# A change to a kernel

A Trainium2 kernel in raw Bass. Each change is traced through the code before it is run; then its result is given, and at the end why.

## The inputs

From the reference program:

~~~python
D_MODEL = 1024
BATCH = 1
SEQ = 256
DEPTH = 2
HEAD_DIM = 64
A_HEADS = D_MODEL // 256
B_HEADS = D_MODEL // 256
C_HEADS = D_MODEL // 128
A_WIDTH = A_HEADS * HEAD_DIM
B_WIDTH = B_HEADS * HEAD_DIM
C_WIDTH = C_HEADS * HEAD_DIM
D_MIX = A_WIDTH + B_WIDTH + C_WIDTH
CHUNK = 128
LN_EPS = 1e-5
RW_DECAY_LORA = 64
RW_A_LORA = 64
RW_GATE_LORA = 128
GN_EPS = 64e-5
C_KV_GROUPS = 2
C_Q_PER_GROUP = C_HEADS // C_KV_GROUPS
C_KV_WIDTH = C_KV_GROUPS * HEAD_DIM
CMP_BLOCK = 32
CMP_STRIDE = 16
CMP_HIDDEN = 2 * HEAD_DIM
SLC_BLOCK = 64
SLC_TOPK = 16
WINDOW = 512
Q_BLOCK = 128
NEG_INF = -1e30
FORCE = 1e4
ROPE_THETA = 500000.0
ROPE_DIM = HEAD_DIM // 4
D_FF = 2816
N_EXPERTS = 8
TOP_K = 2
PLE_DIM = 256
RMS_EPS = 1e-6
N_DENSE = (DEPTH + 1) // 2
N_MOE = DEPTH // 2
A_SIZES = (A_WIDTH, A_WIDTH)
B_SIZES = (B_WIDTH, B_WIDTH, B_WIDTH, RW_DECAY_LORA, RW_A_LORA, RW_GATE_LORA)
C_SIZES = (C_WIDTH,) + (C_KV_WIDTH,) * 6 + (3 * C_HEADS,)
A_COLS = 2 * A_WIDTH
N_MIXERS = 4
def setup_inputs(seed=0):
    out = dict(first_inputs(seed))
    for name, value in second_inputs(seed + 1).items():
        if name != "x":
            out[name + "_2"] = value
    return out
def setup_inputs(seed=0):
    import zlib
    import numpy as np
    out = dict(_drawn_inputs(seed))
    spreads = {}
    factors = {'router_b': 2.801,
     'ada_b_2': 3.617,
     'fox_fb_2': 28.376,
     'pool_scale_2': 3.31,
     'ret_gn_g_2': 3.85,
     'conv_b_2': 8.0,
     'conv_ln_g_2': 3.672,
     'conv_ln_b_2': 42.986}
    for name, (base, spread) in spreads.items():
        noise = np.random.default_rng([zlib.crc32(name.encode()), seed]).standard_normal(out[name].shape)
        drawn = base * np.exp(spread * noise) if base else spread * noise
        out[name] = __import__('jax').numpy.asarray(drawn.astype(out[name].dtype))
    for name, factor in factors.items():
        out[name] = (out[name] * factor).astype(out[name].dtype)
    return out
~~~

## The kernel

This version passes the check below. Parts that the changes do not touch are left out, as marked.

~~~python
import contextlib
import math
import numpy as np
import concourse.bass as bass
from concourse import mybir
from concourse.mybir import EngineType
F32 = mybir.dt.float32
I32 = mybir.dt.int32
ALU = mybir.AluOpType
ACT = mybir.ActivationFunctionType
AXX = mybir.AxisListType.X
WORKERS = (EngineType.PE, EngineType.Activation, EngineType.DVE)
P = 128
SEQ, D = 256, 1024
NT = SEQ // P
KD = D // P
HD = 64
FF = 2816
FB = FF // P
NE = 8
SLOT = 3072
ADA_TILES = 16
NSLOT = 11
NWALK = 4
COLS = SLOT // KD
DIN1, DIN2 = 2840, 2564
NEG = -1e30
# ... lines 28 to 33 stand in the diff
    def __init__(self, nc):
        self.nc, self.counting, self.sems, self.value = nc, True, {}, {}
    def sem(self, key):
        if key not in self.sems:
            self.sems[key] = self.nc.alloc_semaphore(key)
        return self.sems[key]
class Queue:
    def __init__(self, book, q, name, ordered):
        self.book, self.q, self.name, self.ordered = book, q, name, ordered
        self.again()
    def again(self):
        self.count, self.met, self.before, self.key = {}, {}, None, f"start_{self.name}"
        self.ins, self.unsignalled = None, False
    def part(self, stage):
        self.close()
        self.key = f"{stage}_{self.name}"
    def until(self, sem, value):
        if self.met.get(sem, 0) < value:
            self.met[sem] = value
            if not self.book.counting:
                self.q.wait_ge(self.book.sem(sem), value)
    def wait_ge(self, *signals):
        self.close()
        if not self.book.counting:
            for s in signals:
                self.until(*self.book.value[s])
# ... lines 60 to 69 left out
    def then_inc(self, signal):
        assert self.unsignalled
        self.unsignalled = False
        n = self.count[self.key] = self.count.get(self.key, 0) + 1
        if not self.book.counting:
            self.ins.then_inc(self.book.sem(self.key), 1)
            assert signal is None or self.book.value[signal] == (self.key, n), signal
        elif signal is not None:
            assert signal not in self.book.value, signal
            self.book.value[signal] = (self.key, n)
        self.before = (self.key, n)
    def load(self, dst, src, into, signal):
        self.close()
        key = f"landed_{into}"
        n = self.count[key] = self.count.get(key, 0) + 16
        if self.book.counting:
            self.book.value[signal] = (key, n)
        else:
            self.q.dma_start(dst, src).then_inc(self.book.sem(key), 16)
    def apart(self):
        self.close()
        self.met, self.before = {}, None
class Carve:
    def __init__(self, mem, at=0):
        self.mem, self.at, self.size = mem, at, mem.shape[1]
    def __call__(self, *dims):
        n = math.prod(dims)
        ap = self.mem[:, self.at:self.at + n]
        self.at += n
        assert self.at <= self.size, (self.at, self.size)
        if len(dims) == 2:
            ap = ap.rearrange("p (a b) -> p a b", a=dims[0])
        elif len(dims) == 3:
            ap = ap.rearrange("p (a b c) -> p a b c", a=dims[0], b=dims[1])
        elif len(dims) == 4:
            ap = ap.rearrange("p (a b c d) -> p a b c d", a=dims[0], b=dims[1], c=dims[2])
        return ap
def spread(ap, axis, n):
    ap = ap.unsqueeze(axis)
    shape = list(ap.shape)
    shape[axis] = n
    return ap.to_broadcast(shape)
def fields(table, at=0):
    out = {}
    for name, width in table:
# ... lines 115 to 117 left out
def const_arrays():
# ... lines 119 to 121 left out
    both, one, two = {}, {}, {}
    both["ident"] = (s == t)
    both["tri"] = (s <= t)
    diag = np.where(t <= s, 0.0, NEG)
    both["causal"] = np.concatenate([diag, np.zeros((P, P)), diag], 1)
# ... lines 127 to 132 stand in the diff
    one["tri64"] = (s <= t) & same
    one["shift"] = (t == s + 1)
    one["carry"] = (s == P - 1) & (t == 0)
# ... lines 136 to 158 left out
def const_places():
    both, one, two = const_arrays()
    places, shared = fields([(k, v.shape[1]) for k, v in both.items()])
# ... lines 162 to 172 left out
def build(nc, d):
    V, S, T, G = nc.vector, nc.scalar, nc.tensor, nc.gpsimd
    book = Book(nc)
    pe, dve, act = Queue(book, T, "pe", False), Queue(book, V, "dve", True), Queue(book, S, "act", True)
    sp, pool = Queue(book, nc.sync, "sp", False), Queue(book, G, "pool", False)
    queues = (pe, dve, act, sp, pool)
    def sb(name, n, dt=F32):
        return nc.alloc_sbuf_tensor(name, [P, n], dt)[:, :]
    places, shared_width, width1, width2 = const_places()
    h = sb("residual", NT * D).rearrange("p (i n) -> p i n", i=NT)
    xn_flat = sb("natural", NT * D)
    xn = xn_flat.rearrange("p (i n) -> p i n", i=NT)
    xt_flat = sb("transposed", KD * SEQ)
    xt = xt_flat.rearrange("p (k t) -> p k t", k=KD)
    zbuf = sb("z", NT * DIN1)
    cst = sb("constants", max(width1, width2))
# ... lines 189 to 191 left out
    gates_flat = sb("gates2", 2 * D)
    gates2 = gates_flat.rearrange("p (g n) -> p g n", g=2)
    cols = sb("layer_cols", 2 * 96).rearrange("p (l n) -> p l n", l=2)
# ... lines 195 to 201 stand in the diff
    cact, gains = mods[:, 112:112 + KD], mods[:, 96:112]
    z1 = zbuf[:, 0:NT * DIN1].rearrange("p (i n) -> p i n", i=NT)
# ... lines 204 to 211 left out
    def C(name):
        at, n = places[name]
        return cst[:, at:at + n]
    def stats(n):
        return stat[:, 64 + 48 * n:112 + 48 * n]
    def column(l, name):
        at, n = col_at[name]
        return cols[:, l, at:at + n]
    def slot(n):
        return ring[:, n, :]
# ... lines 222 to 228 left out
        at, n = small1[name]
        return slot(SMALL_SLOT)[:, at:at + n]
    def r1(name):
        at, n = rows1[name]
        return slot(ROWS_SLOT)[:, at:at + n]
    def s2(name):
        at, n = small2[name]
        return slot(SMALL2_SLOT)[:, at:at + n]
    def mm(out, stationary, moving, start=True, stop=True):
        return pe(T.matmul, out, stationary, moving, start=start, stop=stop)
    def turn(b, col, src):
        return pe(T.transpose, ps[:, b, col:col + P], src, C("ident"))
    def bank(b, **split):
        return ps[:, b, :].rearrange(f"p ({' '.join(split)} t) -> p {' '.join(split)} t", **split)
# ... lines 243 to 268 left out
            dve(V.tensor_scalar, diag[:, i, :], C("ident"), stat[:, i:i + 1], None, ALU.mult).then_inc(f"{s}.diag{i}")
# ... lines 270 to 351 left out
    def dve_add_residual(i, q, src):
        dve(V.tensor_tensor, h[:, i, q * 512:(q + 1) * 512], h[:, i, q * 512:(q + 1) * 512], src, ALU.add)
# ... lines 354 to 392 left out
        _, a, k, _ = rope_buffers(e)
# ... lines 394 to 398 left out
        _, _, k, _ = rope_buffers(e)
# ... lines 400 to 403 left out
        _, _, k, _ = rope_buffers(e)
# ... lines 405 to 540 left out
        for at in (ZC + 768, ZC + 1024):
# ... lines 542 to 558 left out
        act(S.copy, at_kT, bank(6, a=2)).then_inc(f"at.kT{l}")
# ... lines 560 to 577 left out
        src = bank(6 + i, a=4)
        lo = 1 if i == 0 else 0
# ... lines 580 to 663 left out
        act(S.copy, at_pct, bank(6, a=4)).then_inc(f"at.pct{l}")
# ... lines 665 to 688 left out
        n, per, _, _ = at_scores(ty, i)
# ... lines 690 to 699 left out
        n, per, _, s8g = at_scores(ty, i)
# ... lines 701 to 741 left out
        b, at = 2 + (2 * c + i) % 3, slice(512 * c, 512 * c + 512)
# ... lines 743 to 751 left out
        b, at = 2 + (2 * c + i) % 3, slice(512 * c, 512 * c + 512)
# ... lines 753 to 773 left out
        act(S.copy, rw_loT, bank(2, c=2)).then_inc(f"rw.loT{l}")
# ... lines 775 to 835 left out
        act(S.activation, rw_wn, cum, ACT.Exp, scale=-1.0)
# ... lines 837 to 848 left out
    RW_TURNS = [("kp", rw_kp, rw_pr[:, :, :, 0, :], 2), ("kq", rw_kq, rw_qT.rearrange("p a (i t) -> p a i t", i=NT), 3),
# ... lines 850 to 852 left out
        name, src, _, b = RW_TURNS[e]
# ... lines 854 to 866 left out
        name, _, dst, b = RW_TURNS[e]
        act.wait_ge(f"rw.turn{name}{l}")
        act(S.copy, dst, bank(b, a=2, i=NT)).then_inc(f"rw.{name}T{l}")
# ... lines 870 to 875 left out
        for n, src in enumerate((rw_qT, rw_hT)):
# ... lines 877 to 892 left out
        dve(V.tensor_tensor, rw_invT, spread(C("ident"), 1, 8), rw_lev, ALU.subtract).then_inc(f"rw.first{l}")
# ... lines 894 to 994 left out
        act(S.copy, rw_gT, bank(2, a=2)).then_inc(f"rw.gT{l}")
# ... lines 996 to 1086 left out
    fw = Carve(zbuf)
# ... lines 1088 to 1097 left out
        for half in range(2):
# ... lines 1099 to 1151 left out
        for part in range(2):
            act.load(ada_half[n % 2][part], d["ada"][ada][n][:, part * HALF_W:(part + 1) * HALF_W], f"ada{n % 2}", f"{s}.ada{n}")
    def dve_ada_sum(s, n):
        dve.part("ada")
        dve.wait_ge(f"{s}.ada{n}")
        if n:
            dve.wait_ge(f"{s}.up{n + 2}")
        for k in range(KD):
            row = ada_half[n % 2][k // 4].rearrange("p (k n) -> p k n", k=4)[:, k % 4, :]
# ... lines 1161 to 1177 left out
    def sp_ff(s, tiles, first, slot_free):
        for j in range(FB):
            if j < NSLOT:
                sp.wait_ge(*slot_free[j])
# ... lines 1182 to 1196 stand in the diff
        pe.then_inc("route.logits")
        pe.wait_ge("route.selected")
        mm(ps[:, 5, 0:NE], C("tri"), ro_sel[:, 0, :])
        mm(ps[:, 5, NE:2 * NE], C("tri"), ro_sel[:, 1, :], True, False)
        mm(ps[:, 5, NE:2 * NE], C("ones"), ro_sel[:, 0, :], False, True)
# ... lines 1202 to 1455 stand in the diff
        V.wait_ge(book.sem("all_added"), 4)
        V.memset(stat[:, 8:9], 0.0).then_inc(book.sem("moe_end_dve"), 1)
# ... lines 1458 to 1462 left out
    def pe_ple(l):
# ... lines 1464 to 1466 left out
        for n in range(6):
            c, i, at, width = ple_columns(n)
# ... lines 1469 to 1471 left out
            if c == 0:
                pe.wait_ge(f"{s}.xt{i}")
# ... lines 1474 to 1481 left out
            pe.then_inc(f"{s}.up{n}")
    def act_ple(l):
        s = f"ple{l}"
        act.part("ple")
        for n in range(6):
            _, i, _, width = ple_columns(n)
# ... lines 1488 to 1490 left out
            act(S.activation, pl_sg[:, i, 0:width], ps[:, 4 + n % 2, 0:width], ACT.Sigmoid).then_inc(f"{s}.sig{n}")
    def dve_ple(l):
        s = f"ple{l}"
        dve.part("ple")
        for n in range(6):
            _, i, at, width = ple_columns(n)
            dve.wait_ge(f"{s}.sig{n}", f"{s}.up{n}")
            dve(V.tensor_tensor, pl_sg[:, i, 0:width], pl_sg[:, i, 0:width], ps[:, 6 + n % 2, 0:width], ALU.mult).then_inc(f"{s}.mul{n}")
            dve(V.tensor_tensor, h[:, i, at:at + width], h[:, i, at:at + width], pl_sg[:, i, 0:width], ALU.add).then_inc(f"{s}.add{n}")
# ... lines 1500 to 1513 left out
        for e, (at, name) in enumerate(((8, "g_mix"), (32, "g_ffn"))):
# ... lines 1515 to 1520 left out
        for g, at in enumerate((16, 40)):
# ... lines 1522 to 1582 left out
        dve(V.tensor_copy, cf_y, bank(2, i=2)).then_inc(f"cf.y{l}")
# ... lines 1584 to 1611 left out
        src = bank(3 + which, a=2, i=NT)
# ... lines 1613 to 1625 left out
        act(S.activation, fx_e1, fx_e1, ACT.Exp, scale=-1.0).then_inc(f"fx.exp{l}")
# ... lines 1627 to 1667 left out
        n, _ = fx_scores(i)
# ... lines 1669 to 1724 left out
        act(S.copy, po_dT, bank(5, a=2)).then_inc(f"po.dT{l}")
# ... lines 1726 to 1751 left out
        at = 1540 + 256 * which
# ... lines 1753 to 1791 left out
        dve(V.tensor_copy, re_o, bank(6, i=2))
# ... lines 1793 to 1818 left out
    def dve_residual(s, after, which=None):
# ... lines 1820 to 2097 left out
    def slots_after_mixers1(l):
        done = (*outs1(l), "rope.ready1")
        return [(f"mix{l}.out11",), (f"mix{l}.used1",), (f"rw.out{l}",), (*outs1(l), f"at.blocks{l}")] + [done] * 7
# ... lines 2101 to 2216 left out
    def sp_mixers2(l, free):
# ... lines 2218 to 2222 left out
        sp.wait_ge(*free[SMALL2_SLOT])
# ... lines 2224 to 2226 left out
        for t in range(3):
            sp.wait_ge(*free[t])
# ... lines 2229 to 2237 left out
    def dve_final(s, parts, out, signal):
        dve.wait_ge(f"{s}.gain")
        for i in range(NT):
# ... lines 2241 to 2244 left out
            for q in range(2):
                at = slice(q * 512, (q + 1) * 512)
                dve(V.scalar_tensor_tensor, out=out[:, i, at], in0=h[:, i, at], scalar=stat[:, i:i + 1],
                    in1=slot(FINAL_SLOT)[:, at], op0=ALU.mult, op1=ALU.mult).then_inc(f"{signal}{i}{q}")
    def sp_final(s, n, free):
        sp.wait_ge(free)
        sp.load(slot(FINAL_SLOT)[:, 0:D], d["g_final"][n:n + 1].to_broadcast([P, D]), f"slot{FINAL_SLOT}", f"{s}.gain")
    def sp_program():
# ... lines 2253 to 2256 left out
        after = [(f"ffn0.down{NSLOT + n}",) for n in range(NSLOT - 1)] + [("ffn0.out11",)]
        sp_ple(0, after)
        sp_mixers1(1, [("ple0.up5",), ("ple0.gate1",), ("ple0.gate3",), ("ple0.gate5",)])
# ... lines 2260 to 2266 stand in the diff
        sp_ff("ffnb0", d["ffn2"], 0, slots_after_mixers2(0))
        after = [(f"ffnb0.down{NSLOT + n}",) for n in range(NSLOT - 1)] + [("ffnb0.out11",)]
        sp_mixers2(1, after)
# ... lines 2270 to 2275 left out
    def pe_first():
# ... lines 2277 to 2283 left out
        pe.wait_ge("route.most")
    def pe_second():
        pe.wait_ge("moe.done")
# ... lines 2287 to 2291 left out
    def act_first():
# ... lines 2293 to 2299 left out
        act.wait_ge("route.most")
    def act_second():
        act.wait_ge("moe.done")
# ... lines 2303 to 2309 left out
    def dve_first():
        dve(V.memset, stat[:, 13:14], 1.0).then_inc("one")
        dve_mixers1(0)
        dve.wait_ge("c.silu")
        dve_ff("ffn0", 0)
        dve_residual("ffn0", "ple0")
        dve_norm("ple0")
        dve_scale_xt("ple0", column(0, "g_ple"))
# ... lines 2318 to 2323 stand in the diff
        dve_norm("ple1")
        dve_scale_xt("ple1", column(1, "g_ple"))
        dve_ple(1)
# ... lines 2327 to 2337 left out
    def gathered():
# ... lines 2339 to 2348 left out
    for counting in (True, False):
        book.counting = counting
        for q in queues:
            q.again()
        first()
        apart()
        if counting:
            gathered()
        else:
            most = nc.values_load(most_i[0:1, 0:1], engines=WORKERS, min_val=0, max_val=SEQ)
            with nc.If(most <= P):
                gathered()
                apart()
            with nc.Else():
                everywhere()
# ... lines 2364 to 2366 left out
def column_tiles(w, cols=COLS):
    L, _, n = w.shape
# ... lines 2369 to 2374 left out
def row_tiles(w):
    L = w.shape[0]
    out = np.zeros((L, 3, P, 3, D), np.float32)
    blocks = w.reshape(L, KD, P, D)
# ... lines 2379 to 2381 left out
def ffn_tiles(w1, w3, w2):
    E = w1.shape[0]
    out = np.empty((E, FB, P, 3, D), np.float32)
    for e, w in enumerate((w1, w3)):
# ... lines 2386 to 2391 stand in the diff
    return np.concatenate([np.asarray(values[n], np.float32).reshape(2, P, w) for n, w in table], axis=2)
def pack_rows(table, values):
    return np.concatenate([values[n].reshape(2, w) for n, w in table], axis=1)
def lay_out(a):
    both, one, two = const_arrays()
# ... lines 2397 to 2399 left out
    gates = w_in[:, :, zc + 1280:].reshape(2, D, 2, 4, 3).transpose(0, 1, 4, 3, 2).reshape(2, D, 24)
# ... lines 2401 to 2433 left out
    return {
        "const1": np.concatenate(list(both.values()) + list(one.values()), 1), "const2": np.concatenate(list(two.values()), 1),
        "x": a["x"].reshape(NT, P, D).transpose(1, 0, 2),
        "pos": np.concatenate([tokens(a["positions"]), tokens(a["positions_2"])], 1),
# ... lines 2438 to 2444 stand in the diff
        "ffn2": ffn_tiles(a["ffn_w1_2"], a["ffn_w3_2"], a["ffn_w2_2"]),
    }
def kernel(**inputs):
# ... lines 2448 to 2461 left out
~~~

## The check

Each version is built for the chip and then run in the instruction-level simulator with its race detector on. The run must end, and the outputs must be finite and agree with the reference within bounds. A version can fail by a data race, a semaphore race, a deadlock, NaN or inf, wrong values, a read of memory that it has not written, or a refusal by the build. The simulator fills memory that was never written with NaN and refuses most reads of bytes that still belong to an earlier tile. The race detector takes semaphore waits and drains, with what follows from them, as order. Queue order serves between TensorE's matmuls and transposes, except in the row-tile case below; on another engine it does not order a compute instruction's write after an earlier compute instruction's read, whatever the distance. It also counts as data races, when nothing orders them, two engines on one PSUM bank and 32-partition quadrant, reads included; two matmuls from different row tiles of one tiling mode into one bank and quadrant; and two Pool instructions in which different Q7 cores both read or both write the same 16 partitions, the cores being counted from each operand's start partition. A wait on an engine's compute instruction covers its earlier compute instructions. Most reads of SBUF or PSUM bytes last written under another tensor's name are refused, padding included.

## Change 1, to the kernel above

~~~diff
--- before.py
+++ after.py
@@ -28,6 +28,7 @@
 NCMP = (SEQ - 32) // 16 + 1
 POOLW = (2, 4, 8, 16)
 CONVW = 31
+RANK_AT = (None, 5, 0, 6, 1, 2, 3, 4)
 TILES1 = -(-DIN1 // COLS)
 TILES2 = -(-DIN2 // COLS)
 class Book:
@@ -127,6 +128,8 @@
     both["ones"] = np.ones((P, P))
     both["before"] = np.broadcast_to((np.arange(8)[None, :] < np.arange(8)[:, None]).reshape(1, 64), (P, 64))
     both["slots"] = np.broadcast_to(np.arange(P)[None, :], (P, P))
+    both["ranks"] = np.broadcast_to(np.array(RANK_AT[1:])[None], (P, NE - 1))
+    both["room"] = np.broadcast_to(np.array([(0, 32, 32, 32, 32, 64, 64)[r] for r in RANK_AT[1:]])[None], (P, NE - 1))
     both["inv1"] = np.broadcast_to((1.0 / (f(500000.0) ** (np.arange(0, 16, 2, dtype=f) / f(16)))).astype(f)[None], (P, 8))
     both["inv2"] = np.broadcast_to((f(10000.0) ** (-np.arange(32, dtype=f) / f(32))).astype(f)[None], (P, 32))
     same = (s // 64 == t // 64)
@@ -195,7 +198,8 @@
     mods = sb("modulation", 2 * 48 + 16 + KD)
     posi = nc.alloc_sbuf_tensor("posi", [P, 2 * NT], I32)[:, :]
     most_i = nc.alloc_sbuf_tensor("most_tokens", [P, 1], I32)[:, :]
-    route_mem = sb("routing", 3 * NT * NE + 2 * NT * (NE + 1))
+    order_i = nc.alloc_sbuf_tensor("order", [P, NE], I32)[:, :]
+    route_mem = sb("routing", 5 * NT * NE)
     ring = nc.alloc_sbuf_tensor("ring", [P, NSLOT, SLOT], F32)[:, :, :]
     work = ring.rearrange("p s n -> p (s n)")[:, NWALK * SLOT:]
     ps = nc.alloc_psum_tensor("ps", [P, 8, 512], F32)[:, :, :]
@@ -1182,15 +1186,59 @@
             else:
                 sp.wait_ge(f"{s}.down{j - NSLOT}")
             sp.load(slot(j % NSLOT), tiles[first + j], f"slot{j % NSLOT}", f"{s}.block{j}")
+    NPIECE, RING_PIECES = FB // 2, 5
+    PIECE_HOME = [1, 2, 3, 4, 0]
+    CAP = [P if rank is None else (P, 96, 96, 96, 96, 64, 64)[rank] for rank in RANK_AT]
+    pieces = ring.rearrange("p s n -> p (s n)")[:, 0:RING_PIECES * 2 * SLOT].rearrange("p (s n) -> p s n", s=RING_PIECES)
+    def piece(n):
+        return pieces[:, PIECE_HOME[n % RING_PIECES], :]
+    def piece_up(n, half, k, block, blocks):
+        at = 2 * D * half + 2 * P * k + (block % 2) * P
+        return piece(n)[:, at:at + blocks * P]
+    def piece_down(n, block, q):
+        at = 4 * D + (block % 2) * D + q * 512
+        return piece(n)[:, at:at + 512]
+    def wave_jobs(cap):
+        if cap == P:
+            return [[(0, P, 0, 2 * p, 2)] for p in range(NPIECE)]
+        if cap == 64:
+            waves = [[(64 * g, 64, 0, 4 * w + 2 * g, 2) for g in range(2)] for w in range(NPIECE // 2)]
+            return waves + [[(64 * g, 64, 0, FB - 2 + g, 1) for g in range(2)]]
+        jobs = [[(t, 2 * p, 2) for p in range(4 * s, 4 * s + 4) for t in range(3)] for s in range(2)]
+        jobs.append([(t, b, 1) for b in range(16, FB) for t in range(3)])
+        return [[(32 * g, 32, 32 * t, b, n) for g, (t, b, n) in enumerate(part[w:w + 4])] for part in jobs for w in range(0, len(part), 4)]
+    WAVES, FIRST_WAVE = [], []
+    for e in range(NE):
+        FIRST_WAVE.append(len(WAVES))
+        WAVES += [(e, w, jobs) for w, jobs in enumerate(wave_jobs(CAP[e]))]
+    HOME, PIECE_WAVES = {}, [set() for _ in range(NE * NPIECE)]
+    for g, (e, _, jobs) in enumerate(WAVES):
+        for row, width, token, block, n in jobs:
+            PIECE_WAVES[e * NPIECE + block // 2].add(g)
+            for b in range(n):
+                HOME[e, token, block + b] = (g, b, row, width)
+    LAST_USE = [max(n for n in range(NE * NPIECE) if g in PIECE_WAVES[n]) for g in range(len(WAVES))]
+    def wave_shape(g):
+        jobs = WAVES[g][2]
+        return jobs[-1][0] + jobs[-1][1], jobs[0][4]
     lw = Carve(route_mem)
-    ro_L, ro_ex, ro_sel, ro_pos, ro_gate = lw(NT, NE), lw(NT, NE), lw(NT, NE), lw(NE + 1, NT), lw(NE + 1, NT)
-    ww = Carve(zbuf)
-    ro_gt, ro_eq = ww(NE, NE), ww(NE, NE)
+    ro_L, ro_ex, ro_sel = lw(NT, NE), lw(NT, NE), lw(NT, NE)
+    ro_pos, ro_gate = lw(NE, NT), lw(NE, NT)
+    mw = Carve(zbuf)
+    mo_hidT, mo_hid, mo_silu = mw(4, 2, P), mw(2, 2 * P), mw(2, 2 * P)
+    mo_pickg, mo_gT, mo_y, mo_pick = mw(NT, 3, P), mw(NT, 3, P), mw(3, 512), mw(NT, P)
+    mw = Carve(slot(NSLOT - 1))
+    mo_xg = mw(2, KD * P)
+    ro_pv, ro_gt, ro_eq = mw(NT, NE), mw(NE * NE), mw(NE * NE)
+    ro_cnt, ro_rank, ro_idx = mw(NE), mw(NE), mw(NE)
+    ro_one, ro_tmp = mw(NE - 1, NE - 1), mw(NE - 1, NE - 1)
     ro_sm = stat[:, 48:48 + NT]
+    def expert_tokens(e, k):
+        return mo_xg[:, e % 2, k * CAP[e]:(k + 1) * CAP[e]]
     def pe_route():
         pe.part("route")
         router = column(1, "router").rearrange("p (k e) -> p k e", k=KD)
-        pe.wait_ge("ffn1.xt1", "ffn1.natural")
+        pe.wait_ge("ffn1.xt1")
         for i in range(NT):
             for k in range(KD):
                 mm(ps[:, 4, NE * i:NE * i + NE], xt[:, k, i * P:(i + 1) * P], router[:, k, :], k == 0, k == KD - 1)
@@ -1202,254 +1250,346 @@
         mm(ps[:, 5, 2 * NE:3 * NE], C("ones"), ro_sel[:, 0, :], True, False)
         mm(ps[:, 5, 2 * NE:3 * NE], C("ones"), ro_sel[:, 1, :], False, True)
         pe.then_inc("route.counts")
+        pe_mo_gather(0)
+    def dve_beats(out, x, n):
+        other, own = spread(x, 1, n), spread(x, 2, n)
+        gt, eq = (a[:, 0:n * n].rearrange("p (e j) -> p e j", e=n) for a in (ro_gt, ro_eq))
+        dve(V.tensor_tensor, gt, other, own, ALU.is_gt)
+        dve(V.tensor_tensor, eq, other, own, ALU.is_equal)
+        dve(V.tensor_tensor, eq, eq, C("before").rearrange("p (e j) -> p e j", e=NE)[:, 0:n, 0:n], ALU.mult)
+        dve(V.tensor_tensor, gt, gt, eq, ALU.add)
+        dve(V.tensor_reduce, out, gt, AXX, ALU.add)
     def dve_route():
         dve.part("route")
         dve.wait_ge("route.logits")
         dve(V.tensor_tensor, ro_L, ps[:, 4, 0:NT * NE].rearrange("p (i e) -> p i e", i=NT), spread(column(1, "rb"), 1, NT), ALU.add)
         for i in range(NT):
-            other, own = spread(ro_L[:, i, :], 1, NE), spread(ro_L[:, i, :], 2, NE)
-            dve(V.tensor_tensor, ro_gt, other, own, ALU.is_gt)
-            dve(V.tensor_tensor, ro_eq, other, own, ALU.is_equal)
-            dve(V.tensor_tensor, ro_eq, ro_eq, C("before").rearrange("p (e j) -> p e j", e=NE), ALU.mult)
-            dve(V.tensor_tensor, ro_gt, ro_gt, ro_eq, ALU.add)
-            dve(V.tensor_reduce, ro_sel[:, i, :], ro_gt, AXX, ALU.add)
+            dve_beats(ro_sel[:, i, :], ro_L[:, i, :], NE)
         dve(V.tensor_scalar, ro_sel, ro_sel, 1.5, None, ALU.is_lt).then_inc("route.selected")
         dve(V.tensor_reduce, ro_sm, ro_L, AXX, ALU.max)
         dve(V.tensor_tensor, ro_ex, ro_L, spread(ro_sm, 2, NE), ALU.subtract).then_inc("route.shifted")
+        dve.wait_ge("route.counts")
+        dve(V.tensor_tensor, ro_pv, ps[:, 5, 0:2 * NE].rearrange("p (i e) -> p i e", i=NT), ro_sel, ALU.mult)
+        dve(V.tensor_scalar, ro_pv, ro_pv, -1.0, None, ALU.add)
+        dve(V.tensor_copy, ro_cnt, ps[:, 5, 2 * NE:3 * NE])
+        dve(V.tensor_copy, ro_pos[:, 0, :], ro_pv[:, :, 0])
+        dve_mo_select(0)
+    def dve_order():
+        n = NE - 1
+        dve.part("route")
+        dve_beats(ro_rank[:, 0:n], ro_cnt[:, 1:NE], n)
+        dve(V.tensor_tensor, ro_one, spread(ro_rank[:, 0:n], 1, n), spread(C("ranks"), 2, n), ALU.is_equal)
+        dve(V.tensor_tensor, ro_tmp, ro_one, spread(C("slots")[:, 1:NE], 1, n), ALU.mult)
+        dve(V.tensor_reduce, ro_idx[:, 0:n], ro_tmp, AXX, ALU.add)
+        dve(V.tensor_scalar, ro_idx[:, 0:n], ro_idx[:, 0:n], float(NPIECE), None, ALU.mult)
+        dve(V.tensor_copy, order_i[:, 0:n], ro_idx[:, 0:n])
+        dve(V.tensor_tensor, ro_tmp, ro_one, spread(ro_cnt[:, 1:NE], 1, n), ALU.mult)
+        dve(V.tensor_reduce, ro_idx[:, 0:n], ro_tmp, AXX, ALU.add)
+        dve(V.tensor_tensor, ro_cnt[:, 1:NE], ro_idx[:, 0:n], C("room"), ALU.add)
+        dve(V.tensor_reduce, ro_sm[:, 0:1], ro_cnt, AXX, ALU.max)
+        dve(V.tensor_copy, most_i, ro_sm[:, 0:1]).then_inc("route.most")
+        for i in range(NT):
+            dve(V.tensor_tensor, ro_tmp, ro_one, spread(ro_pv[:, i, 1:NE], 1, n), ALU.mult)
+            dve(V.tensor_reduce, ro_pos[:, 1:NE, i], ro_tmp, AXX, ALU.add)
+        dve_mo_xg(0)
+        dve.part("route")
         dve.wait_ge("route.exp")
         dve(V.tensor_tensor, ro_ex, ro_ex, ro_sel, ALU.mult)
         dve(V.tensor_reduce, ro_sm, ro_ex, AXX, ALU.add)
         dve(V.reciprocal, ro_sm, ro_sm)
         dve(V.tensor_tensor, ro_ex, ro_ex, spread(ro_sm, 2, NE), ALU.mult)
-        dve(V.memset, ro_pos, -1.0)
-        dve(V.memset, ro_gate, 0.0)
-        dve(V.tensor_copy, ro_gate.rearrange("p e i -> p i e")[:, :, 0:NE], ro_ex)
-        pv = ro_pos.rearrange("p e i -> p i e")[:, :, 0:NE]
-        dve.wait_ge("route.counts")
-        dve(V.tensor_tensor, pv, ps[:, 5, 0:2 * NE].rearrange("p (i e) -> p i e", i=NT), ro_sel, ALU.mult)
-        dve(V.tensor_scalar, pv, pv, -1.0, None, ALU.add)
-        dve(V.tensor_reduce, ro_sm[:, 0:1], ps[:, 5, 2 * NE:3 * NE], AXX, ALU.max)
-        dve(V.tensor_copy, most_i, ro_sm[:, 0:1]).then_inc("route.most")
+        dve(V.tensor_copy, ro_gate[:, 0, :], ro_ex[:, :, 0])
+        for i in range(NT):
+            dve(V.tensor_tensor, ro_tmp, ro_one, spread(ro_ex[:, i, 1:NE], 1, n), ALU.mult)
+            dve(V.tensor_reduce, ro_gate[:, 1:NE, i], ro_tmp, AXX, ALU.add)
+        dve.then_inc("route.gates")
     def act_route():
         act.part("route")
         act.wait_ge("route.shifted")
         act(S.activation, ro_ex, ro_ex, ACT.Exp).then_inc("route.exp")
     def sp_moe():
-        for n in range(NE * FB):
-            if n < NSLOT:
-                sp.wait_ge(*slots_after_mixers1(1)[n])
-            else:
-                sp.until("moe_freed", n + 1 - NSLOT)
-            sp.load(slot(n % NSLOT), d["moe"][n], f"slot{n % NSLOT}", f"moe.block{n}")
-    fw = Carve(zbuf)
-    mo_xg, mo_y = fw(KD, P), fw(D)
-    mo_pick, mo_pickg, mo_gT, mo_silu, mo_hid = fw(NT, P), fw(NT, P), fw(NT, P), fw(2, P), fw(2, P)
+        free = slots_after_mixers1(1)
+        order = [None] * NE
+        for n in range(NE * NPIECE):
+            e, p = divmod(n, NPIECE)
+            if n < RING_PIECES:
+                sp.wait_ge(*free[2 * PIECE_HOME[n]], *free[2 * PIECE_HOME[n] + 1])
+            if n == NPIECE:
+                sp.wait_ge("route.most")
+                if not book.counting:
+                    for r in range(1, NE):
+                        order[r] = nc.values_load(order_i[0:1, r - 1:r], engines=(EngineType.SP,), min_val=0, max_val=NPIECE * (NE - 1))
+            if n >= RING_PIECES:
+                sp.until("moe_freed", n + 1 - RING_PIECES)
+            src = d["moe"][n] if e == 0 or book.counting else d["moe"][order[e] + p]
+            sp.load(piece(n), src, f"piece{n % RING_PIECES}", f"moe.piece{n}")
     def dve_mo_select(e):
         dve.part("mo")
         if e:
             dve.wait_ge(f"mo.gathered{e - 1}")
         for i in range(NT):
-            dve(V.tensor_scalar, mo_pick[:, i, :], C("slots"), ro_pos[:, e, i:i + 1], None, ALU.is_equal)
+            dve(V.tensor_scalar, mo_pick[:, i, 0:CAP[e]], C("slots")[:, 0:CAP[e]], ro_pos[:, e, i:i + 1], None, ALU.is_equal)
         dve.then_inc(f"mo.pick{e}")
+    def pe_mo_gather(e):
+        pe.part("mo")
+        pe.wait_ge(f"mo.pick{e}")
+        if e == 0:
+            pe.wait_ge("ffn1.natural")
+        if e > 1:
+            pe.wait_ge(f"mo.gT{e - 2}1")
+        for k in range(KD):
+            for i in range(NT):
+                mm(ps[:, 6 + k // 4, (k % 4) * CAP[e]:(k % 4 + 1) * CAP[e]], xn[:, i, k * P:(k + 1) * P], mo_pick[:, i, 0:CAP[e]],
+                   i == 0, i == NT - 1)
+        pe.then_inc(f"mo.gathered{e}")
+    def dve_mo_xg(e):
+        dve.part("mo")
+        n = CAP[e]
+        dve.wait_ge(f"mo.gathered{e}")
+        for q in range(2):
+            dve(V.tensor_tensor, mo_xg[:, e % 2, 4 * q * n:(4 * q + 4) * n].rearrange("p (k t) -> p k t", k=4),
+                ps[:, 6 + q, 0:4 * n].rearrange("p (k t) -> p k t", k=4), spread(column(1, "g_ffn")[:, 4 * q:4 * q + 4], 2, n), ALU.mult)
+        dve.then_inc(f"mo.xg{e}")
+    def row_places(e, i):
+        if CAP[e] == 96:
+            return mo_pickg[:, i].rearrange("p b t -> p (b t)").rearrange("p (a t) -> p a t", a=4), spread(C("slots")[:, 0:96], 1, 4)
+        if CAP[e] == 64:
+            return mo_pickg[:, i, 0, :].rearrange("p (a t) -> p a t", a=2), spread(C("slots")[:, 0:64], 1, 2)
+        return mo_pickg[:, i, 0, :], C("slots")
     def dve_mo_weights(e):
         dve.part("mo")
         if e:
-            dve.wait_ge(f"mo.pickturn{e - 1}")
-        for i in range(NT):
-            dve(V.tensor_scalar, mo_pickg[:, i, :], C("slots"), ro_pos[:, e, i:i + 1], ro_gate[:, e, i:i + 1], ALU.is_equal, ALU.mult)
+            dve.wait_ge(f"mo.pickturn{e - 1}1")
+        for i in range(NT):
+            out, places = row_places(e, i)
+            dve(V.tensor_scalar, out, places, ro_pos[:, e, i:i + 1], ro_gate[:, e, i:i + 1], ALU.is_equal, ALU.mult)
         dve.then_inc(f"mo.pickg{e}")
-    def pe_mo_gather(e):
+    def pe_mo_pick_turn(e, i):
         pe.part("mo")
-        pe.wait_ge(f"mo.pick{e}")
+        pe.wait_ge(f"mo.pickg{e}", f"mo.added{e - 1}1" if e else "mo.xg1")
+        for b in range(3 if CAP[e] == 96 else 1):
+            turn(6 + i, b * P, mo_pickg[:, i, b, :])
+        pe.then_inc(f"mo.pickturn{e}{i}")
+    def act_mo_pick_turn(e, i):
+        act.part("mo")
+        n = 3 if CAP[e] == 96 else 1
+        act.wait_ge(f"mo.pickturn{e}{i}")
         if e:
-            pe.wait_ge(f"mo.xg{e - 1}")
-        for k in range(KD):
-            for i in range(NT):
-                mm(ps[:, 4 + k // 4, (k % 4) * P:(k % 4 + 1) * P], xn[:, i, k * P:(k + 1) * P], mo_pick[:, i, :], i == 0, i == NT - 1)
-        pe.then_inc(f"mo.gathered{e}")
-    def dve_mo_xg(e):
-        dve.part("mo")
-        dve.wait_ge(f"mo.gathered{e}")
-        for q in range(2):
-            dve(V.tensor_tensor, mo_xg[:, 4 * q:4 * q + 4, :], bank(4 + q, k=4),
-                spread(column(1, "g_ffn")[:, 4 * q:4 * q + 4], 2, P), ALU.mult)
-        dve.then_inc(f"mo.xg{e}")
-    def pe_mo_up(n):
-        e, j = divmod(n, FB)
-        w = slot(n % NSLOT)
+            act.wait_ge(f"mo.scattered{e - 1}1")
+        act(S.copy, mo_gT[:, i, 0:n, :], ps[:, 6 + i, 0:n * P].rearrange("p (b t) -> p b t", b=n)).then_inc(f"mo.gT{e}{i}")
+    def pe_mo_up(g):
+        e, w, jobs = WAVES[g]
         pe.part("mo")
-        pe.wait_ge(f"moe.block{n}")
-        if j == 0:
+        for _, _, _, block, _ in jobs:
+            pe.wait_ge(f"moe.piece{e * NPIECE + block // 2}")
+        if w == 0:
             pe.wait_ge(f"mo.xg{e}")
-        if j > 1:
-            pe.wait_ge(f"mo.hid{n - 2}")
-        elif e:
-            pe.wait_ge(f"mo.added{e - 1}")
+        if g > 1:
+            pe.wait_ge(f"mo.hid{g - 2}")
         for half in range(2):
             for k in range(KD):
-                mm(ps[:, j % 2, half * P:(half + 1) * P], w[:, half * D + k * P:half * D + (k + 1) * P], mo_xg[:, k, :], k == 0, k == KD - 1)
-        pe.then_inc(f"mo.up{n}")
-    def act_mo_silu(n):
-        e, j = divmod(n, FB)
+                for row, width, token, block, n in jobs:
+                    mm(ps[row:row + width, g % 2, half * 2 * P:half * 2 * P + n * P], expert_tokens(e, k)[:, token:token + width],
+                       piece_up(e * NPIECE + block // 2, half, k, block, n), k == 0, k == KD - 1)
+            if half == 0 and g:
+                pe_mo_turn(g - 1)
+        pe.then_inc(f"mo.up{g}")
+    def act_mo_silu(g):
+        rows, n = wave_shape(g)
         act.part("mo")
-        act.wait_ge(f"mo.up{n}")
-        if n > 1:
-            act.wait_ge(f"mo.hid{n - 2}")
-        act(S.activation, mo_silu[:, j % 2, :], ps[:, j % 2, 0:P], ACT.Silu).then_inc(f"mo.silu{n}")
-    def dve_mo_hid(n):
-        e, j = divmod(n, FB)
+        act.wait_ge(f"mo.up{g}")
+        if g > 1:
+            act.wait_ge(f"mo.hid{g - 2}")
+        act(S.activation, mo_silu[0:rows, g % 2, 0:n * P], ps[0:rows, g % 2, 0:n * P], ACT.Silu).then_inc(f"mo.silu{g}")
+    def dve_mo_hid(g):
+        rows, n = wave_shape(g)
         dve.part("mo")
-        dve.wait_ge(f"mo.silu{n}")
-        if n > 1:
-            dve.until("moe_freed", n - 1)
-        dve(V.tensor_tensor, mo_hid[:, j % 2, :], mo_silu[:, j % 2, :], ps[:, j % 2, P:2 * P], ALU.mult).then_inc(f"mo.hid{n}")
+        dve.wait_ge(f"mo.silu{g}")
+        if g > 1:
+            dve.wait_ge(f"mo.turned{g - 2}")
+        dve(V.tensor_tensor, mo_hid[0:rows, g % 2, 0:n * P], mo_silu[0:rows, g % 2, 0:n * P], ps[0:rows, g % 2, 2 * P:2 * P + n * P],
+            ALU.mult).then_inc(f"mo.hid{g}")
+    def pe_mo_turn(g):
+        rows, n = wave_shape(g)
+        pe.part("mo")
+        pe.wait_ge(f"mo.hid{g}")
+        if g:
+            pe.wait_ge(f"mo.hidT{g - 1}")
+        for b in range(n):
+            pe(T.transpose, ps[:, 5, b * P:b * P + rows], mo_hid[0:rows, g % 2, b * P:(b + 1) * P], C("ident")[0:rows, 0:rows])
+        pe.then_inc(f"mo.turned{g}")
+    def act_mo_turn(g):
+        rows, n = wave_shape(g)
+        act.part("mo")
+        act.wait_ge(f"mo.turned{g}")
+        if g > 3:
+            act.wait_ge(f"mo.down{LAST_USE[g - 4]}")
+        act(S.copy, mo_hidT[:, g % 4, 0:n, 0:rows], ps[:, 5, 0:n * P].rearrange("p (b t) -> p b t", b=n)[:, :, 0:rows]).then_inc(f"mo.hidT{g}")
+    def turned_block(e, token, block):
+        g, b, row, width = HOME[e, token, block]
+        return mo_hidT[:, g % 4, b, row:row + width]
     def pe_mo_down(n):
-        e, j = divmod(n, FB)
-        w = slot(n % NSLOT)
+        e, p = divmod(n, NPIECE)
         pe.part("mo")
-        pe.wait_ge(f"mo.hid{n}")
-        if j == 0 and e:
+        pe.wait_ge(f"mo.hidT{max(PIECE_WAVES[n])}")
+        if p == 0 and e:
             pe.wait_ge(f"mo.y{e - 1}")
-        for q in range(2):
-            mm(ps[:, 2 + q, :], mo_hid[:, j % 2, :], w[:, 2 * D + q * 512:2 * D + (q + 1) * 512], j == 0, j == FB - 1)
+        if CAP[e] == 96:
+            for a in range(12):
+                block, row = 2 * p + (a // 3) % 2, 32 * (a % 4)
+                mm(ps[row:row + 32, 2 + a // 4, :], turned_block(e, 32 * (a % 3), block), piece_down(n, block, a // 6),
+                   p == 0, p == NPIECE - 1)
+        else:
+            for block in (2 * p, 2 * p + 1):
+                for q in range(2):
+                    out = ps[:, 2 + q, :] if CAP[e] == P else ps[64 * q:64 * q + 64, 2, :]
+                    mm(out, turned_block(e, 0, block), piece_down(n, block, q), block == 0, block == FB - 1)
         pe.key = "moe_freed"
         pe.then_inc(f"mo.down{n}")
     def act_mo_y(e):
         act.part("mo")
-        act.wait_ge(f"mo.down{e * FB + FB - 1}")
+        act.wait_ge(f"mo.down{(e + 1) * NPIECE - 1}")
         if e:
-            act.wait_ge(f"mo.scattered{e - 1}")
+            act.wait_ge(f"mo.scattered{e - 1}1")
+        for b in range({P: 2, 96: 3, 64: 1}[CAP[e]]):
+            act(S.copy, mo_y[:, b, :], ps[:, 2 + b, :])
+        act.then_inc(f"mo.y{e}")
+    def pe_mo_scatter(e, i):
+        pe.part("mo")
+        pe.wait_ge(f"mo.y{e}", f"mo.gT{e}{i}")
+        if i:
+            pe.wait_ge(f"mo.added{e}0")
+        elif e + 2 < NE:
+            pe.wait_ge(f"mo.xg{e + 2}")
+        else:
+            pe.wait_ge(f"mo.gT{min(e + 1, NE - 1)}1")
         for q in range(2):
-            act(S.copy, mo_y[:, q * 512:(q + 1) * 512], ps[:, 2 + q, :])
-        act.then_inc(f"mo.y{e}")
-    def pe_mo_pick_turn(e):
-        pe.part("mo")
-        pe.wait_ge(f"mo.pickg{e}")
-        if e:
-            pe.wait_ge(f"mo.added{e - 1}")
-        for i in range(NT):
-            turn(6, i * P, mo_pickg[:, i, :])
-        pe.then_inc(f"mo.pickturn{e}")
-    def act_mo_pick_turn(e):
-        act.part("mo")
-        act.wait_ge(f"mo.pickturn{e}")
-        act(S.copy, mo_gT, ps[:, 6, 0:2 * P].rearrange("p (i t) -> p i t", i=NT)).then_inc(f"mo.gT{e}")
-    SCATTER_BANKS = (0, 1, 6, 7)
-    def pe_mo_scatter(e):
-        pe.part("mo")
-        pe.wait_ge(f"mo.y{e}", f"mo.gT{e}", f"mo.hid{e * FB + FB - 1}")
-        for n, b in enumerate(SCATTER_BANKS):
-            mm(ps[:, b, :], mo_gT[:, n // 2, :], mo_y[:, (n % 2) * 512:(n % 2 + 1) * 512])
-        pe.then_inc(f"mo.scattered{e}")
-    def dve_mo_add(e):
+            if CAP[e] == P:
+                rows = [(q, 0, P)]
+            elif CAP[e] == 96:
+                rows = [(0, 0, P), (1, 0, 64)] if q == 0 else [(1, 64, P), (2, 0, P)]
+            else:
+                rows = [(0, 64 * q, 64 * q + 64)]
+            for n, (b, lo, hi) in enumerate(rows):
+                mm(ps[:, 6 + q, :], mo_gT[lo:hi, i, 0 if CAP[e] == P else b, :], mo_y[lo:hi, b, :], n == 0, n == len(rows) - 1)
+        pe.then_inc(f"mo.scattered{e}{i}")
+    def dve_mo_add(e, i):
         dve.part("mo")
-        dve.wait_ge(f"mo.scattered{e}")
-        for n, b in enumerate(SCATTER_BANKS):
-            dve_add_residual(n // 2, n % 2, ps[:, b, :])
-        dve.then_inc(f"mo.added{e}")
+        dve.wait_ge(f"mo.scattered{e}{i}")
+        for q in range(2):
+            dve_add_residual(i, q, ps[:, 6 + q, :])
+        dve.then_inc(f"mo.added{e}{i}")
     def pe_gathered():
-        pe_mo_gather(0)
-        for e in range(NE):
-            pe_mo_up(e * FB)
-            for j in range(FB):
-                if j + 1 < FB:
-                    pe_mo_up(e * FB + j + 1)
-                pe_mo_down(e * FB + j)
-                if j == 1:
-                    pe_mo_pick_turn(e)
-            if e + 1 < NE:
-                pe_mo_gather(e + 1)
-            pe_mo_scatter(e)
+        for g in range(len(WAVES) + 1):
+            if g < len(WAVES):
+                pe_mo_up(g)
+            else:
+                pe_mo_turn(g - 1)
+            for n in range(NE * NPIECE):
+                if max(PIECE_WAVES[n]) == g - 1:
+                    pe_mo_down(n)
+            if g < len(WAVES):
+                e, w, _ = WAVES[g]
+                if w == 1 and e + 1 < NE:
+                    pe_mo_gather(e + 1)
+                if w in (3, 4) and e:
+                    pe_mo_scatter(e - 1, w - 3)
+                if w == 5:
+                    pe_mo_pick_turn(e, 0)
+                    pe_mo_pick_turn(e, 1)
+        for i in range(NT):
+            pe_mo_scatter(NE - 1, i)
     def act_gathered():
-        for e in range(NE):
-            for j in range(FB):
-                act_mo_silu(e * FB + j)
-                if j == 2:
-                    act_mo_pick_turn(e)
-            act_mo_y(e)
+        for g in range(len(WAVES) + 1):
+            if g:
+                act_mo_turn(g - 1)
+            if g < len(WAVES):
+                act_mo_silu(g)
+                e, w, _ = WAVES[g]
+                if w == 0 and e:
+                    act_mo_y(e - 1)
+                if w == 5:
+                    act_mo_pick_turn(e, 0)
+                    act_mo_pick_turn(e, 1)
+        act_mo_y(NE - 1)
     def dve_gathered():
-        dve_mo_select(0)
-        dve_mo_xg(0)
-        for e in range(NE):
-            dve_mo_weights(e)
-            for j in range(FB):
-                dve_mo_hid(e * FB + j)
-                if j == 2 and e + 1 < NE:
-                    dve_mo_select(e + 1)
-            if e + 1 < NE:
+        for g in range(len(WAVES)):
+            e, w, _ = WAVES[g]
+            dve_mo_hid(g)
+            if w == 0 and e + 1 < NE:
+                dve_mo_select(e + 1)
+            if w == 1 and e + 1 < NE:
                 dve_mo_xg(e + 1)
-            dve_mo_add(e)
+            if w == 2:
+                dve_mo_weights(e)
+            if w in (3, 4) and e:
+                dve_mo_add(e - 1, w - 3)
+        for i in range(NT):
+            dve_mo_add(NE - 1, i)
         dve.part("moe_end")
         dve(V.memset, stat[:, 8:9], 0.0).then_inc("moe.done")
     aw = Carve(zbuf)
-    al_gate, al_silu, al_hid, al_zero = aw(NE, SEQ), aw(2, SEQ), aw(2, SEQ), aw(P)
+    al_gate, al_silu, al_hid = aw(NE, SEQ), aw(2, SEQ), aw(2, SEQ)
     al_rep = xn_flat.rearrange("p (i e t) -> p i e t", i=NT, e=NE)
     def pe_spread_gates():
-        T.wait_ge(book.sem("all_rep"), 3)
+        T.wait_ge(book.sem("all_rep"), 2)
         for n in range(4):
             i, e0 = divmod(n, 2)
             for e in range(4):
                 t = T.matmul(ps[:, n, e * P:(e + 1) * P], al_rep[:, i, 4 * e0 + e, :], C("ident"), start=True, stop=True)
             t.then_inc(book.sem("all_spread"), 1)
-        for b in range(4, 8):
-            T.matmul(ps[:, b, :], al_zero, cst[:, 0:512], start=True, stop=False)
         T.wait_ge(book.sem("all_gate"), 4)
     def dve_spread_gates():
-        V.memset(al_zero, 0.0).then_inc(book.sem("all_rep"), 1)
-        for i in range(NT):
-            V.tensor_copy(al_rep[:, i], spread(ro_ex[:, i, :], 2, P)).then_inc(book.sem("all_rep"), 1)
+        V.wait_ge(book.sem(book.value["route.gates"][0]), book.value["route.gates"][1])
+        for i in range(NT):
+            V.tensor_copy(al_rep[:, i], spread(ro_gate[:, :, i], 2, P)).then_inc(book.sem("all_rep"), 1)
         for n in range(4):
             i, e0 = divmod(n, 2)
             V.wait_ge(book.sem("all_spread"), n + 1)
             V.tensor_copy(al_gate[:, 4 * e0:4 * e0 + 4, i * P:(i + 1) * P], bank(n, e=4)).then_inc(book.sem("all_gate"), 1)
         V.wait_ge(book.sem("all_gate"), 4)
-    def pe_all_up(turn, j):
-        w = slot(j)
-        landed, n = book.value[f"moe.block{j}"]
-        T.wait_ge(book.sem(landed), turn * 16 + n)
-        if j > 1:
-            T.wait_ge(book.sem("all_hid"), turn * NSLOT + j - 1)
+    def pe_all_up(n):
+        landed, value = book.value[f"moe.piece{n // 2}"]
+        T.wait_ge(book.sem(landed), value)
+        if n > 1:
+            T.wait_ge(book.sem("all_hid"), n - 1)
         for half in range(2):
             for k in range(KD):
-                t = T.matmul(ps[:, 2 * half + j % 2, 0:SEQ], w[:, half * D + k * P:half * D + (k + 1) * P], xt[:, k, :],
-                             start=k == 0, stop=k == KD - 1)
+                t = T.matmul(ps[:, 2 * half + n % 2, 0:SEQ], piece_up(n // 2, half, k, n, 1), xt[:, k, :], start=k == 0, stop=k == KD - 1)
         t.then_inc(book.sem("all_up"), 1)
-    def pe_all_down(turn, j):
-        w = slot(j)
-        T.wait_ge(book.sem("all_hid"), turn * NSLOT + j + 1)
+    def pe_all_down(n):
+        T.wait_ge(book.sem("all_hid"), n + 1)
         for i in range(NT):
             for q in range(2):
-                t = T.matmul(ps[:, 4 + 2 * i + q, :], al_hid[:, j % 2, i * P:(i + 1) * P],
-                             w[:, 2 * D + q * 512:2 * D + (q + 1) * 512], start=False, stop=False)
-        t.then_inc(book.sem("moe_freed"), 1)
-    def act_all_silu(turn, j):
-        S.wait_ge(book.sem("all_up"), turn * NSLOT + j + 1)
-        if j > 1:
-            S.wait_ge(book.sem("all_hid"), turn * NSLOT + j - 1)
-        S.activation(al_silu[:, j % 2, :], ps[:, j % 2, 0:SEQ], ACT.Silu).then_inc(book.sem("all_silu"), 1)
-    def dve_all_hid(turn, e, j):
-        V.wait_ge(book.sem("all_silu"), turn * NSLOT + j + 1)
-        V.tensor_tensor(al_silu[:, j % 2, :], al_silu[:, j % 2, :], al_gate[:, e, :], ALU.mult).then_inc(book.sem("all_weighted"), 1)
-        V.wait_ge(book.sem("all_weighted"), turn * NSLOT + j + 1)
-        if j > 1:
-            V.wait_ge(book.sem("moe_freed"), turn * NSLOT + j - 1)
-        V.tensor_tensor(al_hid[:, j % 2, :], al_silu[:, j % 2, :], ps[:, 2 + j % 2, 0:SEQ], ALU.mult).then_inc(book.sem("all_hid"), 1)
+                t = T.matmul(ps[:, 4 + 2 * i + q, :], al_hid[:, n % 2, i * P:(i + 1) * P], piece_down(n // 2, n, q),
+                             start=n == 0, stop=n == NE * FB - 1)
+        if n % 2:
+            t.then_inc(book.sem("moe_freed"), 1)
+        else:
+            t.then_inc(book.sem("all_down"), 1)
+    def act_all_silu(n):
+        S.wait_ge(book.sem("all_up"), n + 1)
+        if n > 1:
+            S.wait_ge(book.sem("all_hid"), n - 1)
+        S.activation(al_silu[:, n % 2, :], ps[:, n % 2, 0:SEQ], ACT.Silu).then_inc(book.sem("all_silu"), 1)
+    def dve_all_hid(n):
+        V.wait_ge(book.sem("all_silu"), n + 1)
+        V.tensor_tensor(al_silu[:, n % 2, :], al_silu[:, n % 2, :], al_gate[:, n // FB, :], ALU.mult).then_inc(book.sem("all_weighted"), 1)
+        V.wait_ge(book.sem("all_weighted"), n + 1)
+        if n > 1:
+            V.wait_ge(book.sem(("all_down", "moe_freed")[n % 2]), n // 2)
+        V.tensor_tensor(al_hid[:, n % 2, :], al_silu[:, n % 2, :], ps[:, 2 + n % 2, 0:SEQ], ALU.mult).then_inc(book.sem("all_hid"), 1)
     def everywhere():
         pe_spread_gates()
         dve_spread_gates()
-        with nc.Fori(0, NE, engines=WORKERS) as e, nc.Fori(0, FB // NSLOT, engines=WORKERS) as c:
-            turn = e * (FB // NSLOT) + c
-            pe_all_up(turn, 0)
-            for j in range(NSLOT):
-                if j + 1 < NSLOT:
-                    pe_all_up(turn, j + 1)
-                pe_all_down(turn, j)
-                act_all_silu(turn, j)
-                dve_all_hid(turn, e, j)
-        for b in range(4, 8):
-            t = T.matmul(ps[:, b, :], al_zero, cst[:, 0:512], start=False, stop=True)
-        t.then_inc(book.sem("all_end"), 1)
-        V.wait_ge(book.sem("all_end"), 1)
+        pe_all_up(0)
+        for n in range(NE * FB):
+            if n + 1 < NE * FB:
+                pe_all_up(n + 1)
+            pe_all_down(n)
+            act_all_silu(n)
+            dve_all_hid(n)
+        V.wait_ge(book.sem("moe_freed"), NE * NPIECE)
         for n in range(4):
             at = h[:, n // 2, (n % 2) * 512:(n % 2 + 1) * 512]
             V.tensor_tensor(at, at, ps[:, 4 + n, :], ALU.add).then_inc(book.sem("all_added"), 1)
@@ -2260,7 +2400,10 @@
         sp.wait_ge(*outs1(1))
         sp.load(cst[:, shared_width:width2], d["const2"], "const", "const2")
         sp_moe()
-        after = [(f"mo.down{NE * FB - NSLOT + n}",) for n in range(NSLOT)]
+        after = [(f"mo.down{NE * NPIECE - 1}",)] * NSLOT
+        for n in range(NE * NPIECE - RING_PIECES, NE * NPIECE):
+            at = 2 * PIECE_HOME[n % RING_PIECES]
+            after[at:at + 2] = [(f"mo.down{n}",)] * 2
         sp_ple(1, after)
         sp_final("final1", 0, after[FINAL_SLOT][0])
         sp_mixers2(0, [("ple1.up5",), ("ple1.gate1",), ("ple1.gate3",), ("ple1.gate5",)])
@@ -2318,6 +2461,7 @@
         dve_ple(0)
         dve_mixers1(1)
         dve_route()
+        dve_order()
         dve.wait_ge("route.most")
     def dve_second():
         dve.wait_ge("moe.done")
@@ -2386,6 +2530,11 @@
         out[:, :, :, e] = w.reshape(E, KD, P, FB, P).transpose(0, 3, 2, 1, 4).reshape(E, FB, P, D)
     out[:, :, :, 2] = w2.reshape(E, FB, P, D)
     return out.reshape(E * FB, P, 3 * D)
+def expert_pieces(w1, w3, w2):
+    E, n = w1.shape[0], FB // 2
+    up = [w.reshape(E, KD, P, n, 2 * P).transpose(0, 3, 2, 1, 4).reshape(E, n, P, 2 * D) for w in (w1, w3)]
+    down = w2.reshape(E, n, 2, P, D).transpose(0, 1, 3, 2, 4).reshape(E, n, P, 2 * D)
+    return np.concatenate(up + [down], axis=3).reshape(E * n, P, 6 * D)
 def by_partition(v):
     return v.reshape(v.shape[0], -1, P).transpose(0, 2, 1)
 def pack(table, values):
@@ -2438,7 +2587,7 @@
         "small1": small1, "rows1": rows1, "rows1b": rows1b, "w_in": column_tiles(w_in), "w_out": row_tiles(w_out),
         "kc_w1": cmp_w1(a["nsa_kc_w1"]), "vc_w1": cmp_w1(a["nsa_vc_w1"]), "ple_proj": ple,
         "ple_gate": column_tiles(a["ple_gate_w"]), "ffn": ffn_tiles(a["ffn_w1"], a["ffn_w3"], a["ffn_w2"]),
-        "moe": ffn_tiles(a["moe_w1"][0], a["moe_w3"][0], a["moe_w2"][0]),
+        "moe": expert_pieces(a["moe_w1"][0], a["moe_w3"][0], a["moe_w2"][0]),
         "g_final": np.concatenate([a["g_final"], a["final_g_2"]]).reshape(2, D),
         "small2": small2, "rows2": rows2, "cols": cols.transpose(1, 0, 2), "c": c[0], "ada": column_tiles(a["ada_w_2"]),
         "w_in2": column_tiles(w_in2), "w_out2": row_tiles(a["w_out_2"]),
~~~

### Trace

1. The diff, hunk by hunk.
 - `RANK_AT` is new and orders experts 1..7 by token count into the positions 1..7.
 - Constants `ranks` and `room` (7 columns each) join the shared block of `cst`.
 - `order_i` (I32, [P, 8]) is new; `route_mem` goes from 84 to 80 columns.
 - Weights now come in pieces of 6144 columns in five homes over ring slots 0..9. `zbuf` and slot 10 are carved anew.
 - Routing: `pe_mo_gather(0)`, `dve_mo_select(0)` and `dve_mo_xg(0)` move before the branch; `dve_order` is new.
 - The MoE body becomes waves: banks 0/1 up, 2..4 down, 5 turned hidden, 6/7 gather, pick turn and scatter, with semaphores `mo.*` and `moe_freed`.
 - `everywhere` becomes fully unrolled, with `all_down` beside `moe_freed`.
 - `after` in the SP program, `dve_first` and the host layout `expert_pieces` follow.

2. Capacities. `RANK_AT` = (None,5,0,6,1,2,3,4) gives `CAP` = 128, 64, 128, 64, 96, 96, 96, 96. `room` adds 0, 32 or 64, so `most <= P` means each position's count fits its capacity. `ranks` reads `RANK_AT[1:]`, so `ro_one[r, j]` is 1 where the rank of expert j+1 is the one wanted at position r+1. `order_i` then holds 11 times the expert number, at most 77, which is `max_val`; adding p up to 10 gives 87, the last of 88 pieces. The indices close.

3. Space. `zbuf` has 5680 columns. The carve is 1024+512+512+768+768+1536+256 = 5376. Slot 10 holds 2048+16+64+64+8+8+8+49+49 = 2314 of 3072. `route_mem` holds 5 times 16 = 80. Five homes of 6144 end at 30720, exactly the start of slot 10. All fit, with no overlap between pieces and `mo_xg`.

4. Does DVE write slot 10 too early? `dve_beats` follows `route.logits`, whose PE work follows `ffn1.xt1`, a norm of the residual. That residual takes the mixer outputs, so the mixers are behind it; the parts between are left out, so this is only probable.

5. Waves. For 128: 11 waves of one job. For 64: five waves of two jobs with two blocks, then blocks 20 and 21, six waves. For 96: two groups of 12 jobs give 3 waves each, and 18 single-block jobs give 4,4,4,4,2, so 11 waves. Every expert has waves 0..5, so the hooks at `w` = 0, 1, 2, 3, 4 and 5 all fire.

6. Piece order. For 96 the last waves of pieces 0..3 are 0, 1, 2, 2, and of pieces 8, 9, 10 are 7, 8, 10. Downs therefore issue in ascending n, and `moe_freed` reaching n-4 means piece n-5 was used. An up of a 64 wave needs two new pieces while two are still held, four of five. The ring does not starve.

7. Down layout at 96. Index a = 6q + 3·parity + t goes to bank 2+a//4, row 32(a%4). `mo_pickg` is four copies of 96 slots, flat offset 32a, the same order. q=0 reads bank rows (0, all), (1, 0:64); q=1 reads (1, 64:128), (2, all). They match, and the parity partial sums are added by the scatter. Each down group owns its quadrant, so its start flag clears only its own bits, as the Trainium skill's PSUM page states for a zero region. In the scatter the 64-row matmuls keep row 0 for bank 6 and row 64 for bank 7, so two 64-row tiles never meet in one bank.

8. The wave pipeline. PE up(g) issues half 0, turn(g-1), then half 1. turn(g-1) waits `mo.hid{g-1}` and `mo.hidT{g-2}`. ACT runs turn(g-1) before silu(g), and needs turn(g-1), which PE issues before finishing up(g). DVE hid(g) waits `mo.turned{g-2}`. `act_mo_turn(g)` waits `LAST_USE[g-4]`: for wave 0 of a 96 expert that is piece 1, downed in PE iteration 2, well before wave 4. No cycle here.

9. Banks 6 and 7, middle expert e=3. At w=1 gather(4) waits `mo.gT21`. At w=3 `pe_mo_scatter(2, 0)` has e+2 = 4 < 8 and waits `mo.xg4`, produced by DVE at w=1 of expert 3. At w=4 scatter(2,1) waits `mo.added20`. At w=5 the pick turn waits `mo.added21`. ACT then makes `mo.gT31`. The chain goes forward throughout.

10. Banks 6 and 7, last expert e=7. There is no gather(8). At w=3 the call is `pe_mo_scatter(6, 0)`. Is its wait one that has been produced? `elif e + 2 < NE` is 8 < 8, false. The else branch is `pe.wait_ge(f"mo.gT{min(e + 1, NE - 1)}1")`, with min(7, 7) = 7: the wait is for `mo.gT71`.
 `mo.gT71` comes from `act_mo_pick_turn(7, 1)`, which first waits `mo.pickturn71`. PE signals that in `pe_mo_pick_turn(7, 1)`, called at `if w == 5` of expert 7, two waves after the scatter in PE's own program. PE stands at w=3 on a signal that only its later instruction can cause.
 The reverse edges confirm it: `pe_mo_pick_turn(7, 0)` waits `mo.added61`, and `act_mo_pick_turn(7, 0)` waits `mo.scattered61`, both of which need scatter 6.

11. Might the wait be absent or already met? `until` skips only a value already met on that semaphore. `mo.gT71` is a late count of ACT's `mo` semaphore, later than `mo.hidT` of the wave before, so it is not met and is emitted. The counting pass registers all signals without running waits, so no missing name stops the build. For e=7 at the tail the same expression gives `mo.gT71`, already produced by then; only e=6 breaks.

12. Is the branch taken? `nc.If(most <= P)` runs `gathered()`. 256 tokens with two choices over eight experts average 64 each, and the capacities by rank seem made for such counts; the actual counts cannot be formed from the printed lines. Were it not taken, `everywhere` looks consistent: `all_down` counts even blocks, `moe_freed` odd ones, and `n // 2` is the right count for block n-2 (n=2 waits `all_down` 1, n=3 waits `moe_freed` 1).

13. Weighing. The only firm fault is the wait in `pe_mo_scatter(6, 0)`, certain on every schedule once the gathered branch runs. The slot 10 reuse is merely unseen in part. The forecast is that PE blocks at wave 3 of the eighth expert, with ACT, DVE and SP then stalling behind it: a deadlock.

Verdict before the run: it deadlocks (chance of passing: 6 in 100).

### Result

The version deadlocked.

~~~text
DeadlockException: Deadlock detected!
simulate(): machine quiescent with 39 timeline(s) still parked — deadlock:
  Core 0: PE waits for ACT, ACT waits for PE.
  The program has branches, so an instruction said to be still to come may never run.
  Core 0: PE is stuck at I-10037 (Matmult, kernel.py:68): mo_act (Sem164) is 170 and must be >= 176. ACT I-11204 (TensorCopy, kernel.py:68) would add 1, but comes 1 instruction after I-11203, where ACT is stuck; 19 more instructions would add to it.
  Core 0: ACT is stuck at I-11203 (EventSemaphore, just before kernel.py:68): mo_pe (Sem152) is 175 and must be >= 177. PE I-100
~~~

## Trying a fix

Step 10 found this fault. PE I-10037 needs `mo_act` 176, the count of `mo.gT71`, and finds 170. ACT needs `mo_pe` 177, `mo.turned70`, but PE stands at 175, before `mo.scattered60`. The message is cut in its ACT line. A repair can name the last finished reader of banks 6 and 7: `mo.gT61`.

~~~diff
--- before.py
+++ after.py
@@ -1463,5 +1463,5 @@
             pe.wait_ge(f"mo.xg{e + 2}")
         else:
-            pe.wait_ge(f"mo.gT{min(e + 1, NE - 1)}1")
+            pe.wait_ge(f"mo.gT{e}1")
         for q in range(2):
             if CAP[e] == P:
~~~

With e = 6 the wait is for `mo.gT61`, made after wave 5 of expert 6; it follows the last pick turn in both banks, and no gather comes in between. With e = 7 the signal stays `mo.gT71`. No count or space changes. The remaining risk is a race or wrong value in the last expert or after it, which the deadlock hid; the waits printed there look complete, so a pass is likely. Chance of passing: 86 in 100.

The patched version passed the check.

The pass confirms that waiting on `mo.gT{e}1` cures the fault; the patched version was not run on a chip. It gives up no part of the change and adds no needless order. The 176 takes each `mo_y` copy to add 1; the helper lines are left out, but the 170 that the message found comes out on the same count. The 177 is a count of PE's own signals and does not rest on it. One place remains to mend: `max_val=SEQ` is too low for `most`, since 256 tokens at the second rank plus 32 of `room` make 288.

## Why change 1 failed

The deciding rule comes from the code: a queue must not wait on a signal that only its own later instruction can cause. Before the change `pe_mo_scatter(e)` ran within its own expert and waited on `mo.y{e}`, `mo.gT{e}` and that expert's last `mo.hid`, whose PE work PE had already issued. These are real semaphore waits, so a chip would hang too (not run).

The trace in hindsight. Step 10 decided it, and step 11 showed that the wait is emitted. The waves, ring pieces, carve sums and capacities recount correctly. Step 4 rested on left-out lines. Step 12 could not form the token counts; the message settles that doubt, since PE and ACT stand inside the gathered branch. Step 13's stall of DVE and SP is likely, as the message names only PE and ACT. The patched version passed with this one wait changed. The reading of `everywhere` in step 12 stays not run.

To carry over. Where a software-pipelined loop delays one expert's work into the next one's waves, evaluate each index-clamped wait for the second-to-last expert as well as the last. Check that its producer does not depend on a later instruction of the waiting queue.
